# A change to a kernel

A Trainium2 kernel in raw Bass for eight cores. Each change is traced through the code before it is run; then its result is given, and at the end why.

## The inputs

From the reference program:

~~~python
D_MODEL = 1024
BATCH = 1
SEQ = 512
DEPTH = 1
N_META = 16
CHUNK = 64
PAD = CHUNK - N_META
M_HEADS = 4
R_HEADS = 4
HEAD_DIM = D_MODEL // (M_HEADS + R_HEADS)
M_WIDTH = M_HEADS * HEAD_DIM
R_WIDTH = R_HEADS * HEAD_DIM
MIX_WIDTH = M_WIDTH + R_WIDTH
PROJ_WIDTH = 4 * M_WIDTH + 4 * R_WIDTH + 2 * M_HEADS
PEER_HEADS = 8
PEER_KEYS = 128
PEER_EXPERTS = PEER_KEYS * PEER_KEYS
PEER_TOPK = 16
PEER_QDIM = 256
PEER_TOKEN_BLOCK = 256
ROPE_BASE = 10000.0
EPS = 1e-6
kernel_name = "hymba_mlstm_retnet_peer_block"
F32 = jnp.float32
_drawn_inputs = setup_inputs
def setup_inputs(seed: int = 0) -> dict:
    key = jax.random.key(seed)
    ks = jax.random.split(key, 16)
    nrm = jax.random.normal
    x = nrm(ks[0], (BATCH, SEQ, D_MODEL), F32)
    meta_tokens = nrm(ks[1], (N_META, D_MODEL), F32)
    norm1_w = 1.0 + 0.01 * nrm(ks[2], (DEPTH, D_MODEL), F32)
    w_in = nrm(ks[3], (DEPTH, D_MODEL, PROJ_WIDTH), F32) * D_MODEL ** -0.5
    i_bias = 0.1 * nrm(ks[4], (DEPTH, M_HEADS), F32)
    f_bias = jnp.linspace(3.0, 6.0, M_HEADS, dtype=F32)[None, :] + 0.01 * nrm(ks[5], (DEPTH, M_HEADS), F32)
    gate_bias = jnp.concatenate([i_bias, f_bias], axis=-1)
    m_norm_w = 1.0 + 0.01 * nrm(ks[6], (DEPTH, M_WIDTH), F32)
    r_norm_w = 1.0 + 0.01 * nrm(ks[7], (DEPTH, R_WIDTH), F32)
    w_out = nrm(ks[8], (DEPTH, MIX_WIDTH, D_MODEL), F32) * MIX_WIDTH ** -0.5
    norm2_w = 1.0 + 0.01 * nrm(ks[9], (DEPTH, D_MODEL), F32)
    peer_w_query = nrm(ks[10], (DEPTH, D_MODEL, PEER_HEADS * PEER_QDIM), F32) * D_MODEL ** -0.5
    peer_sub_keys = nrm(ks[11], (DEPTH, 2, PEER_KEYS, PEER_QDIM // 2), F32) * (PEER_QDIM // 2) ** -0.5
    peer_w_down = nrm(ks[12], (DEPTH, PEER_EXPERTS, D_MODEL), F32) * D_MODEL ** -0.5
    peer_w_up = nrm(ks[13], (DEPTH, PEER_EXPERTS, D_MODEL), F32) * PEER_HEADS ** -0.5
    final_norm_w = 1.0 + 0.01 * nrm(ks[14], (D_MODEL,), F32)
    return {"x": x, "meta_tokens": meta_tokens, "norm1_w": norm1_w, "w_in": w_in,
            "gate_bias": gate_bias, "m_norm_w": m_norm_w, "r_norm_w": r_norm_w, "w_out": w_out,
            "norm2_w": norm2_w, "peer_w_query": peer_w_query, "peer_sub_keys": peer_sub_keys,
            "peer_w_down": peer_w_down, "peer_w_up": peer_w_up, "final_norm_w": final_norm_w}
def setup_inputs(seed=0):
    import zlib
    import numpy as np
    out = dict(_drawn_inputs(seed))
    spreads = {}
    factors = {'m_norm_w': 23.843, 'r_norm_w': 41.726, 'norm2_w': 21.29, 'final_norm_w': 33.123}
    for name, (base, spread) in spreads.items():
        noise = np.random.default_rng([zlib.crc32(name.encode()), seed]).standard_normal(out[name].shape)
        drawn = base * np.exp(spread * noise) if base else spread * noise
        out[name] = __import__('jax').numpy.asarray(drawn.astype(out[name].dtype))
    for name, factor in factors.items():
        out[name] = (out[name] * factor).astype(out[name].dtype)
    return out
~~~

## The kernel

This version passes the check below. Parts that the changes do not touch are left out, as marked.

~~~python
import math
from contextlib import ExitStack
import concourse.bass as bass
from concourse import mybir
F32 = mybir.dt.float32
F32R = mybir.dt.float32r
F16 = mybir.dt.float16
BF16 = mybir.dt.bfloat16
U32 = mybir.dt.uint32
ALU = mybir.AluOpType
ACT = mybir.ActivationFunctionType
AX = mybir.AxisListType
CORES = 8
P = 128
D = 1024
KD = D // P
SEQ = 512
META = 16
PAD = 16
TOK = PAD + META + SEQ
NQ = SEQ // CORES
MH, RH = 4, 4
NH = MH + RH
HQ = MH * NQ
# ... lines 25 to 31 left out
SMALL = 32
ROWS = [SMALL, P, P, P, P]
KT = len(ROWS)
# ... lines 35 to 38 left out
FIRST_ROWS, SECOND_ROWS, THIRD_ROWS = (slice(n * SMALL, (n + 1) * SMALL) for n in range(3))
STACK = slice(0, 3 * SMALL)
BIG = slice(1, KT)
KHALF = TOK // 2
S_BANK = [4, 6]
U_BANK = [6, 2]
OWN_AT = 288
# ... lines 46 to 53 stand in the diff
G_FIRST = TOK // 2
RING = 8
B_Q = 0
B_KM = B_Q + KD + 1
B_KR_LAST = B_KM + MH
B_KR = [B_KM - 1] + list(range(B_KR_LAST, B_KR_LAST + RH - 1))
B_O = B_KR_LAST + RH - 1
B_V = B_O + KD
B_WO = B_V + NH
B_PQ = B_WO + NH
# ... lines 64 to 68 left out
C_END = C_PAST + NQ
GRING = 9
DRING = 4
# ... lines 72 to 91 stand in the diff
                      keys_in, consts_in, gate_consts, rope_in, ret_in, w_experts, out):
    ctx = ExitStack()
    with ctx:
        def sb(name, shape, dt=F32, scope=ctx):
            return scope.enter_context(nc.sbuf_tensor(name, shape, dt))
        def sem(name):
            return ctx.enter_context(nc.semaphore(name))
# ... lines 99 to 107 left out
        ident = sb("ident", [P, P])
# ... lines 109 to 111 left out
        own_rstd = sb("own_rstd", [P, 2])
# ... lines 113 to 119 left out
        wk_h, wk_l, gain2, h_res, h_gained, fgain, hg = share_place(
            "wk_place", [("wk_h", [P, 2, D], F32R), ("wk_l", [P, 2, D], F32R)],
            [(n, [P, D // 2], F32) for n in ("gain2", "h_res", "h_gained", "fgain")] + [("hg", [P, D], F32)])
        with ExitStack() as mixer_rows:
            xn_h = sb("xn_h", [P, KT, D], F32R, mixer_rows)
            with ExitStack() as region:
                x_cols = sb("x_cols", [P, KD, TOK], scope=region)
# ... lines 127 to 145 stand in the diff
        for i, slot in enumerate(PQ_SLOT):
# ... lines 147 to 153 stand in the diff
            [("gmask", [P, 2, TOPK, NQ], F32), ("diag", [P, DRING, NQ], F32), ("junk2", [P, D // 2], BF16),
             ("query_rows", [P, 2, 2 * P], F32), ("qx", [P, 2, 2 * P], F32), ("sc", [P, 2, 2, NKEY], F32)])
# ... lines 156 to 173 left out
        rope, xt2, y = share_place("rope_place", [("rope", [P, 2, TOK], F32)], [("xt2", [P, KD // 2, 2, NQ], F32), ("y", [P, NH, NQ], F32)])
        xq = sb("xq", [P, KD, NQ])
        ret = sb("ret", [P, 2, TOK])
        gb = sb("gb", [G_ROWS, 1])
# ... lines 178 to 189 left out
        ps = ctx.enter_context(nc.psum_tensor("ps", [P, 8, 512], F32))
        x_loaded = [sem(f"x_loaded{t}") for t in range(KT)]
# ... lines 192 to 194 left out
        first_loaded, wg_loaded, const_loaded, rope_loaded, ret_loaded, table_loaded = (
            sem(n) for n in ("first_loaded", "wg_loaded", "const_loaded", "rope_loaded", "ret_loaded", "table_loaded"))
# ... lines 197 to 199 left out
        q_rows_ready, q_tr = sem("q_rows_ready"), sem("q_tr")
        wv_loaded = [sem(f"wv_loaded{g}") for g in range(2)]
        w_used, k_hi, k_first, k_lo, k_done, k_turned = (sem(n) for n in ("w_used", "k_hi", "k_first", "k_lo", "k_done", "k_turned"))
        act_step, dve_step = sem("act_step"), sem("dve_step")
        nt_sum, nt_r, nt_rows, nt_hi, nt_lo, xq_ready, own_r_ready, xn_hi, xn_split = (
            sem(n) for n in ("nt_sum", "nt_r", "nt_rows", "nt_hi", "nt_lo", "xq_ready", "own_r_ready", "xn_hi", "xn_split"))
# ... lines 206 to 209 left out
        s_done, p_ready, p_turned, p_hi, p_lo, sr_done, pr_ready, pr_turned, pr_hi, pr_lo = (
            sem(n) for n in ("s_done", "p_ready", "p_turned", "p_hi", "p_lo", "sr_done", "pr_ready", "pr_turned", "pr_hi", "pr_lo"))
# ... lines 212 to 226 left out
        def tile_cols(t):
            return slice(T0[t], T0[t] + ROWS[t])
        def token_rstd(r, t):
            return rstd_rep[0:r, t, 0:1]
        def token_rstd_sq(r, t):
# ... lines 232 to 236 left out
        def pair(j):
            return slice(j * P, (j + 1) * P)
# ... lines 239 to 249 left out
        q_rows = hx[:, :, :].rearrange("p g n -> p (g n)")
        query_part = [ap[:, :, :].rearrange("p g n -> p (g n)") for ap in (hx, tmp, hsq, og)]
        def halves(ap):
# ... lines 253 to 260 stand in the diff
        def _(sp):
            def load_block(b):
                n = ring_use(b)
                if n >= RING:
                    before = RINGED[n - RING]
                    if before == B_KR[0]:
                        sp.wait_ge(k_first, 1)
                    elif before in B_KR:
                        sp.wait_ge(k_lo, B_KR.index(before))
                    else:
                        sp.wait_ge(w_used, blocks_used(before))
                sp.dma_start(raw[:, n % RING, :], w_blocks[b, :, :]).then_inc(w_loaded[n % RING], 16)
            def load_tokens(t):
                sp.dma_start(xf[0:ROWS[t], t, :], x_keys[tile_cols(t), :]).then_inc(x_loaded[t], 16)
            sp.dma_start(gain_col[:, :], gain1_in).then_inc(first_loaded, 16)
            for n in range(KD // 2):
# ... lines 277 to 294 stand in the diff
            for b in range(B_O, B_O + 3):
                load_block(b)
            sp.dma_start(head_gain[:, :, :], head_gain_in).then_inc(table_loaded, 16)
            sp.dma_start(keys_t[:, :, :], keys_in).then_inc(table_loaded, 16)
            for b in range(B_O + 3, B_V):
                load_block(b)
            sp.wait_ge(s_done, 2)
            for h in range(NH):
                sp.dma_start(wv[:, h, :], w_blocks[B_V + h, :, :]).then_inc(wv_loaded[h // MH], 16)
            sp.dma_start(h_res[:, :], x_own_in).then_inc(res_loaded, 16)
            sp.dma_start(gain2[:, :], gain2_in).then_inc(res_loaded, 16)
            sp.dma_start(fgain[:, :], final_gain).then_inc(res_loaded, 16)
            for b in range(B_WO, B_PQ):
                load_block(b)
            def load_queries(i):
                for n in range(4):
                    sp.dma_start(query_place(i)[:, n, :], w_blocks[B_PQ + 4 * i + n, :, :]).then_inc(pq_loaded[i], 16)
            sp.wait_ge(pa_done, KD // 2)
            load_queries(0)
            sp.wait_ge(w_used, blocks_used(B_V + MH - 1))
            load_queries(2)
            sp.wait_ge(pa_done, 2 * (KD // 2))
            load_queries(1)
            sp.wait_ge(w_used, blocks_used(B_WO - 1))
            load_queries(3)
            sp.wait_ge(f_dve, 1)
            sp.dma_start(out[:, 0:512], hg[0:NQ, 0:512]).then_inc(stored, 16)
            sp.wait_ge(stored, 32)
        @block.gpsimd
        def _(pool):
            def split_low(h):
                pool.wait_ge(k_hi, h + 1)
                nc.gpsimd.tensor_tensor(wk_l[:, h % 2, :], raw[:, ring_use(B_KR[h]) % RING, :], wk_h[:, h % 2, :].bitcast(F32),
                                        ALU.subtract).then_inc(k_lo, 1)
            nc.gpsimd.memset(ident[:, :], 1.0).then_inc(ident_ready, 1)
# ... lines 330 to 336 left out
            for n in range(PAIRS * TOPK):
# ... lines 338 to 342 left out
                if 2 * n == PQ_SLOT[1]:
                    pool.wait_ge(w_used, blocks_used(B_PQ + 7))
# ... lines 345 to 350 left out
        def _(act):
            own = [0]
            def link(ins):
                own[0] += 1
                ins.then_inc(act_step, 1)
                act.wait_ge(act_step, own[0])
            nc.scalar.preload_act_table_set("natural_log_exp_and_others")
            def high_cols(k):
# ... lines 359 to 362 left out
                nc.scalar.mul(xt_h[:, k, :], x_cols[:, k, :], gain_col[:, k:k + 1]).then_inc(nt_hi, 1)
            def token_sums(n):
# ... lines 365 to 371 stand in the diff
                act.wait_ge(nt_sum, KT)
                for r, ts in ((P, BIG), (SMALL, slice(0, 1))):
                    last = nc.scalar.activation(sums[0:r, ts], sums[0:r, ts], ACT.Ln, bias=EPS, scale=1.0 / D)
                link(last)
                for r, ts in ((P, BIG), (SMALL, slice(0, 1))):
                    count = ts.stop - ts.start
                    nc.scalar.activation(rstd_sq[0:r, ts], sums[0:r, ts], ACT.Exp, scale=-1.0).then_inc(nt_r, 1)
                    nc.scalar.activation(rstd_rep[0:r, ts, :], sums[0:r, ts].unsqueeze(2).broadcast_to([r, count, MH]), ACT.Exp, scale=-0.5).then_inc(nt_r, 1)
            def high_rows(n):
                t = NORM_OF[n]
                act.wait_ge(x_loaded[t], 16)
                if t == 0:
                    nc.scalar.copy(xn_h[SECOND_ROWS, t, :], xf[FIRST_ROWS, t, :])
                nc.scalar.copy(xn_h[0:ROWS[t], t, :], xf[0:ROWS[t], t, :]).then_inc(xn_hi, 1)
            def split_high(h):
                b = ring_use(B_KR[h])
                act.wait_ge(w_loaded[b % RING], 16 * (b // RING + 1))
                if h >= 2:
                    act.wait_ge(k_done, h - 1)
                nc.scalar.copy(wk_h[:, h % 2, :], raw[:, b % RING, :]).then_inc(k_hi, 1)
# ... lines 392 to 397 left out
                    act.wait_ge(wg_loaded, 16)
                    nc.scalar.copy(wg_split[:, :, 0, :], wg[:, :, :]).then_inc(wg_hi, 1)
# ... lines 400 to 417 stand in the diff
            for t in range(KT):
                bank, at = ROWS_AT[t]
                nc.scalar.copy(rstd_row[:, tile_cols(t)], ps[0:MH, bank, at:at + ROWS[t]])
            for dst, bank in ((slice(0, G_FIRST), 6), (slice(G_FIRST, TOK), 7)):
                for gate, row in ((gf, F_ROW), (gi, 0)):
# ... lines 423 to 436 stand in the diff
                act.wait_ge(qr_done, b + 1)
                nc.scalar.copy(query_part[b], ps[:, QP_BANK + b, :]).then_inc(qr_ready, 1)
            for b in range(4):
                high_qp(b)
            def decay(j):
                act.wait_ge(u_done, j + 1)
                nc.scalar.activation(halves(prob[:, j, :]), both(U_BANK[j]), ACT.Exp, bias=own_col[:, j:j + 1]).then_inc(d_exp, 1)
            act.wait_ge(u_done, 1)
            link(nc.scalar.copy(own_col[:, 0:2], ps[:, U_BANK[0] + 1, OWN_AT:OWN_AT + 2]))
# ... lines 446 to 458 stand in the diff
                for k in range(2 * b, 2 * b + 2):
                    ins = nc.scalar.mul(paT[:, g, k, :], ps[:, PX_BANKS[g][b], (k % 2) * HQ:(k % 2 + 1) * HQ], gain_col[:, k:k + 1])
                ins.then_inc(pa_ready, 1)
            def head_rstd(g):
                act.wait_ge(mean_ready, g + 1)
                for j in range(2):
                    last = nc.scalar.activation(hsq[:, g, pair(j)], hx[:, g, pair(j)], ACT.Square, bias=hstat[:, g, 1, j:j + 1],
                                                accum_out=hstat[:, g, 2, j:j + 1])
                link(last)
                link(nc.scalar.activation(hstat[:, g, 2, :], hstat[:, g, 2, :], ACT.Ln, bias=EPS, scale=1.0 / P))
                nc.scalar.activation(hstat[:, g, 3, :], hstat[:, g, 2, :], ACT.Exp, scale=-0.5).then_inc(hr_ready, 1)
# ... lines 470 to 482 stand in the diff
            head_rstd(0)
            read_weighted(1, 1)
# ... lines 485 to 489 left out
            def read_side(s):
                if s == 0:
                    act.wait_ge(side_done, 1)
                else:
                    act.wait_ge(w_used, blocks_used(B_PQ + 3))
# ... lines 495 to 498 left out
            def read_query(i):
                act.wait_ge(w_used, blocks_used(B_PQ + 4 * i + 3))
# ... lines 501 to 514 left out
            nc.scalar.activation(out_halves(junk2[:, :]), sums_of_both, ACT.Square, accum_out=sums[:, KT:KT + 1]).then_inc(h_squared, 1)
# ... lines 516 to 529 left out
            def expert_diagonal(i, k):
# ... lines 531 to 537 left out
                nc.scalar.mul(diag[:, n % DRING, :], gmask[:, i % 2, k, :], acts[:, i, k:k + 1]).then_inc(diag_ready, 1)
# ... lines 539 to 550 left out
            nc.scalar.activation(junk2[:, :], ps[:, 6, :], ACT.Square, accum_out=sums[:, KT + 2:KT + 3]).then_inc(y_squared, 1)
            act.wait_ge(y_summed, 1)
            link(nc.scalar.activation(sums[:, KT + 3:KT + 4], ps[:, 7, 0:1], ACT.Ln, bias=EPS, scale=1.0 / D))
            nc.scalar.activation(rstd[:, KT + 1:KT + 2], sums[:, KT + 3:KT + 4], ACT.Exp, scale=-0.5).then_inc(f_r, 1)
            act.wait_ge(f_dve, 1)
            nc.scalar.dma_start(out[:, 512:D], hg[NQ:P, 0:512]).then_inc(stored, 16)
        @block.vector
        def _(dve):
# ... lines 559 to 564 left out
            def link(ins):
                step(ins)
                behind()
            def low_cols(k):
                dve.wait_ge(nt_hi, k + 1)
                nc.vector.scalar_tensor_tensor(xt_l[:, k, :], x_cols[:, k, :], gain_col[:, k:k + 1], xt_h[:, k, :].bitcast(F32),
                                               ALU.mult, ALU.subtract).then_inc(nt_lo, 1)
            def low_tokens(n):
                t = NORM_OF[n]
                dve.wait_ge(xn_hi, n + 1)
                low_rows = xn_h[THIRD_ROWS, t, :] if t == 0 else xn_l[:, t, :]
                nc.vector.tensor_tensor(low_rows, xf[0:ROWS[t], t, :], xn_h[0:ROWS[t], t, :].bitcast(F32), ALU.subtract).then_inc(xn_split, 1)
            for k in range(KD):
                low_cols(k)
                if k == 1:
                    dve.wait_ge(wg_hi, 1)
                    nc.vector.tensor_tensor(wg_split[:, :, 1, :], wg[:, :, :], wg_split[:, :, 0, :].bitcast(F32), ALU.subtract).then_inc(wg_lo, 1)
            dve.wait_ge(k_hi, 1)
# ... lines 583 to 590 stand in the diff
                nc.vector.tensor_tensor(two_tiles(qp_l, b), ps[:, QP_BANK + b, :], two_tiles(qp_h, b).bitcast(F32), ALU.subtract).then_inc(qp_lo, 1)
            def turn_keys(h):
                slot = h % 2
                dve.wait_ge(k_done, h + 1)
                if h >= 2:
                    dve.wait_ge(sr_done, 1)
                src = ps[:, 2 * slot:2 * slot + 2, 0:KHALF]
                for a, b in ((high, low), (low, high)):
# ... lines 599 to 609 stand in the diff
            for dst, bank in ((slice(0, G_FIRST), 6), (slice(G_FIRST, TOK), 7)):
                for gate, row in ((gf, F_ROW), (gi, 0)):
                    part = slice(G_ROWS + row, G_ROWS + row + MH)
                    last = nc.vector.tensor_tensor(gate[:, dst], gate[:, dst], ps[part, bank, 0:dst.stop - dst.start], ALU.add)
            link(last)
            link(nc.vector.tensor_tensor(g_rows[:, 0:2, :], g_rows[:, 0:2, :], rstd_row.unsqueeze(1).broadcast_to([MH, 2, TOK]), ALU.mult))
# ... lines 616 to 628 stand in the diff
                                        rope[src, 1, OWN].unsqueeze(1).broadcast_to([P // 2, RH, NQ]), ALU.mult)
            link(nc.vector.tensor_tensor(per_head(qrot[:, :]), per_head(qT[:, 1, :]), rope[:, 0, OWN].unsqueeze(1).broadcast_to([P, RH, NQ]), ALU.mult))
            nc.vector.tensor_tensor(qrot[:, :], qrot[:, :], prob[:, 0, 0:HQ], ALU.add).then_inc(rot_ready, 1)
            past = consts[:, C_PAST:C_PAST + NQ]
            def weigh_memory(j):
                dve.wait_ge(d_exp, j + 1)
                link(nc.vector.tensor_tensor(prob[:, j, OWN], prob[:, j, OWN], past, ALU.mult))
                dve.wait_ge(s_done, j + 1)
                nc.vector.scalar_tensor_tensor(halves(prob[:, j, :]), both(S_BANK[j]), SCALE, halves(prob[:, j, :]), ALU.mult, ALU.mult,
                                               accum_out=hsum[:, j:j + 1]).then_inc(p_ready, 1)
# ... lines 639 to 652 stand in the diff
                for j in range(2):
                    values = ps[:, V_BANK[g], pair(j)]
                    scale, by = (rden[:, j:j + 1], og[:, 0, pair(j)]) if g == 0 else (1.0, consts[:, C_ONE:C_ONE + P])
                    last = nc.vector.scalar_tensor_tensor(hx[:, g, pair(j)], values, scale, by, ALU.mult, ALU.mult, accum_out=hstat[:, g, 0, j:j + 1])
                link(last)
                nc.vector.tensor_scalar(hstat[:, g, 1, :], hstat[:, g, 0, :], -1.0 / P, None, ALU.mult).then_inc(mean_ready, 1)
# ... lines 659 to 663 left out
            def head_outputs(g):
                dve.wait_ge(hr_ready, g + 1)
                behind()
                nc.vector.tensor_tensor(by_pair(tmp[:, g, :]), by_pair(tmp[:, g, :]), hstat[:, g, 3, :].unsqueeze(2).broadcast_to([P, 2, P]),
                                        ALU.mult).then_inc(yn_ready, 1)
            dve.wait_ge(ret_loaded, 16)
            weigh_retention(0)
# ... lines 671 to 676 stand in the diff
            dve.wait_ge(g_log, 1)
            nc.vector.tensor_tensor(gi, gi, rstd_row, ALU.add).then_inc(g_u, 1)
            turn_keys(3)
# ... lines 680 to 682 left out
            dve.wait_ge(floor_ready, 1)
            dve.wait_ge(p_ready, 2)
# ... lines 685 to 698 stand in the diff
            head_outputs(1)
            dve.wait_ge(res_loaded, 48)
            for half in range(2):
                if half == 0:
                    dve.wait_ge(out_first, 1)
                else:
                    dve.wait_ge(w_used, blocks_used(B_PQ - 1))
                cols = slice(half * 2 * P, (half + 1) * 2 * P)
                nc.vector.tensor_tensor(h_gained[:, cols], ps[:, OUT_BANK[half], 0:2 * P], gain2[:, cols], ALU.mult).then_inc(hg_ready, 1)
# ... lines 708 to 711 left out
            def route(i):
# ... lines 713 to 729 left out
                if i == 0:
                    nc.vector.tensor_tensor(eidx[:, 0, 0:1], topf[:, 0, 0:1], topf[:, 1, 0:1], ALU.add).then_inc(best_routed, 1)
# ... lines 732 to 750 left out
                nc.vector.tensor_tensor(dist[:, i, :], tv[:, :], tv[:, 0:1].broadcast_to([P, TOPK]), ALU.subtract).then_inc(dist_ready, 1)
                behind()
                experts(i, 1)
            def experts(i, half):
# ... lines 755 to 765 left out
                done = 1 if i == half == 0 else 0
                nc.vector.tensor_copy(eidx[:, i, half * TOP8 + done:(half + 1) * TOP8], sel[:, half, done:TOP8]).then_inc(routed, 1)
# ... lines 768 to 772 left out
            def gate_mask(i):
# ... lines 774 to 779 left out
                nc.vector.tensor_tensor(gmask[:, i % 2, :, :], consts[:, C_MASK:C_MASK + NQ].unsqueeze(1).broadcast_to(full),
                                        gates[:, i, :].unsqueeze(2).broadcast_to(full), ALU.mult).then_inc(gated, 1)
# ... lines 782 to 793 left out
            nc.vector.scalar_tensor_tensor(hg[:, 0:512], ps[:, 6, :], rstd[:, KT + 1:KT + 2], fgain[:, :], ALU.mult, ALU.mult).then_inc(f_dve, 1)
        @block.tensor
        def _(pe):
# ... lines 797 to 800 left out
            def block_of(b):
                n = ring_use(b)
                if B_V <= b < B_WO:
                    pe.wait_ge(wv_loaded[(b - B_V) // MH], 16 * MH)
                    return wv[:, b - B_V, :]
                if b >= B_PQ:
                    i, part = divmod(b - B_PQ, 4)
# ... lines 808 to 811 left out
            def own_columns_times(b0, bank, ks):
                for k in ks:
                    w = block_of(b0 + k)
                    for half in range(2):
                        ins = nc.tensor.matmul(column_tile(bank, half), xq[:, k, :], w[:, half * 512:(half + 1) * 512], start=k == 0, stop=k == KD - 1)
                    ins.then_inc(w_used, 1)
            pe.wait_ge(wg_lo, 1)
            for k in range(KD):
                pe.wait_ge(nt_lo, k + 1)
# ... lines 821 to 824 left out
            def retention_keys(h, cs=range(2)):
                pe.wait_ge(*((k_lo, h) if h else (k_first, 1)))
                if h >= 2:
                    pe.wait_ge(k_turned, h - 1)
                for c in cs:
                    cols = slice(c * KHALF, (c + 1) * KHALF)
                    for k in range(KD):
                        w = slice(k * P, (k + 1) * P)
                        ins = three(ps[:, 2 * (h % 2) + c, 0:KHALF], (wk_h[:, h % 2, w], wk_l[:, h % 2, w]), (xt_h[:, k, cols], xt_l[:, k, cols]),
                                    k == 0, k == KD - 1)
                if cs[-1] == 1:
# ... lines 836 to 841 stand in the diff
            for t in range(KT):
                r = ROWS[t]
                bank, at = ROWS_AT[t]
                nc.tensor.matmul(ps[0:MH, bank, at:at + r], rstd_rep[0:r, t, :], ident[0:r, 0:r], start=True, stop=True)
            bank, at = OWN_RSTD_AT
            last_half = slice(OWN0, OWN0 + NQ)
# ... lines 848 to 856 stand in the diff
                ins = nc.tensor.transpose(ps[:, QT_BANK, h * P:(h + 1) * P], q_rows[:, h * P:(h + 1) * P], ident[:, :])
            ins.then_inc(q_tr, 1)
            retention_keys(3, range(1, 2))
            def retention_scores(j):
                if j == 0:
                    pe.wait_ge(rot_ready, 1)
                else:
                    pe.wait_ge(k_turned, RH)
# ... lines 865 to 872 left out
            turned = [block_of(B_KM + h) for h in range(MH)]
            pe.wait_ge(q_ready, 1)
            for j in range(2):
                if j == 1:
                    pe.wait_ge(pr_ready, 1)
                for half in range(2):
                    for odd in range(2):
                        h = 2 * j + odd
                        ins = nc.tensor.matmul(column_tile(QP_BANK + 2 * j + half, odd), qT[:, 0, h * NQ:(h + 1) * NQ], turned[h][:, half * 512:(half + 1) * 512],
                                               start=True, stop=True)
# ... lines 883 to 890 stand in the diff
                    at = (k % 2) * HQ + j * P
                    part, in_part = query_part[2 * j + k // 4], slice(k % 4 * P, (k % 4 + 1) * P)
# ... lines 893 to 899 stand in the diff
                    for k in range(KD):
                        if j == c == 0 and k % 2 == 0:
                            pe.wait_ge(qp_lo, k // 2 + 1)
                        ins = three(ps[:, S_BANK[j] + c, 0:KHALF], (qp_h[:, k, pair(j)], qp_l[:, k, pair(j)]), (xt_h[:, k, cols], xt_l[:, k, cols]),
                                    k == 0, k == KD - 1)
                ins.then_inc(s_done, 1)
            def spread_gates(j):
                if j == 1:
                    pe.wait_ge(k_turned, RH)
                else:
                    pe.wait_ge(qp_lo, 4)
                    pe.wait_ge(g_u, 1)
                    for odd in range(2):
                        part = slice(odd * NQ, (odd + 1) * NQ)
                        for n in range(2):
                            at = OWN_AT + 2 * n
                            nc.tensor.matmul(ps[part, U_BANK[0] + 1, at:at + 2], own_rows[:, n, :], ident[0:MH, odd:MH:2], start=True, stop=True)
                at = TOK + 2 * j * P + NQ
# ... lines 918 to 942 stand in the diff
                        pe.wait_ge(*before[k])
                    w = slice(k * P, (k + 1) * P)
                    at = (k % 2) * HQ
                    out_ap = ps[:, PX_BANKS[g][k // 2], at:at + HQ]
                    nc.tensor.matmul(out_ap, xn_h[STACK, 0, w], p_h[STACK, 0, :], start=True, stop=False)
                    for t in range(1, KT):
# ... lines 949 to 951 left out
            def head_values(g):
# ... lines 953 to 961 left out
                ins.then_inc(w_used, MH)
            def turn_heads(g):
                pe.wait_ge(yn_ready, g + 1)
                for j in range(2):
                    ins = nc.tensor.transpose(ps[:, Y_BANK, g * HQ + j * P:g * HQ + (j + 1) * P], tmp[:, g, pair(j)], ident[:, :])
                ins.then_inc(y_tr, 1)
            def residual(bank):
# ... lines 969 to 980 stand in the diff
            weighted_tokens(1, pr_h, pr_l, range(2, KD))
            turn_heads(0)
            pe.wait_ge(res_loaded, 48)
            for group in range(2):
                for half in range(2):
                    nc.tensor.matmul(column_tile(OUT_BANK[group], half)[:, 0:2 * P], ident[:, half * NQ:(half + 1) * NQ],
                                     h_res[:, group * 2 * P:(group + 1) * 2 * P], start=True, stop=False)
            head_values(1)
            def out_rows(h, group):
# ... lines 990 to 993 left out
                if group == 1:
                    ins.then_inc(w_used, 1)
# ... lines 996 to 1014 left out
            def first_query(part, side, ks):
                pe.wait_ge(xt2_second if part else xt2_first, 1)
# ... lines 1017 to 1023 left out
            def turn_first(side):
                pe.wait_ge(query_read, side + 1)
                nc.tensor.transpose(turned_query(0, side), query_rows[:, 0, side * P:(side + 1) * P], ident[:, :]).then_inc(q_turned, 1)
            def expert_query(i):
                for part in range(2):
# ... lines 1029 to 1033 left out
                    ins.then_inc(w_used, 2)
            def turn_queries(i):
                pe.wait_ge(query_read, i + 2)
                for half in range(2):
                    nc.tensor.transpose(turned_query(i, half), query_rows[:, i % 2, half * P:(half + 1) * P], ident[:, :]).then_inc(q_turned, 1)
# ... lines 1039 to 1050 left out
            first_query(1, 1, all_k[2:]).then_inc(w_used, 4)
# ... lines 1052 to 1054 left out
            nc.tensor.matmul(ps[:, 7, 1:2], consts[:, C_MASK:C_MASK + 2 * NQ], sums[:, KT:KT + 1], start=True, stop=True).then_inc(h_summed, 1)
            for half in range(2):
                part = slice(half * NQ, (half + 1) * NQ)
                nc.tensor.matmul(ps[:, 1 - half, :], consts[part, C_MASK:C_MASK + 2 * NQ], h_gained[part, :], start=True, stop=True).then_inc(doubled, 1)
# ... lines 1059 to 1081 left out
            nc.tensor.matmul(ps[:, 7, 0:1], consts[:, C_MASK:C_MASK + 2 * NQ], sums[:, KT + 2:KT + 3], start=True, stop=True).then_inc(y_summed, 1)
def shape_constants(np):
# ... lines 1084 to 1091 left out
    ret = np.zeros((2, NQ, RH // 2, TOK), f32)
# ... lines 1093 to 1096 left out
    gate_consts, rope = [], []
# ... lines 1098 to 1109 left out
        rope.append(np.stack([np.cos(ang), sin], axis=1).astype(f32))
    return consts, ret.reshape(P, RH // 2, TOK), gate_consts, rope
def kernel(x, meta_tokens, norm1_w, w_in, gate_bias, m_norm_w, r_norm_w, w_out, norm2_w,
# ... lines 1113 to 1126 left out
    part = [w_in0[:, n * MH * P:(n + 1) * MH * P] for n in range(8)]
# ... lines 1128 to 1133 left out
    consts, ret, gate_consts, rope = shape_constants(np)
# ... lines 1135 to 1167 left out
~~~

## The check

Each version is built for the chip and then run in the instruction-level simulator with its race detector on. The run must end, and the outputs must be finite and agree with the reference within bounds. A version can fail by a data race, a semaphore race, a deadlock, NaN or inf, wrong values, a read of memory that it has not written, or a refusal by the build. The simulator fills memory that was never written with NaN and refuses most reads of bytes that still belong to an earlier tile.

## Change 1, to the kernel above

~~~diff
--- before.py
+++ after.py
@@ -46,8 +46,8 @@
 ROWS_AT = [(6, KHALF), (6, KHALF + SMALL), (7, KHALF), (5, 0), (5, P)]
 OWN_RSTD_AT = (5, 2 * P)
 R_BANK = [6, 4]
-TURN_BANK = 6
-TURN_SMALL = 4
+TURN_BANK = [6, 2]
+TURN_SMALL = [4, 5]
 NORM_OF = [KT - 1] + list(range(KT - 1))
 F_ROW = 32
 G_ROWS = 2 * F_ROW
@@ -72,20 +72,21 @@
 WARM_FROM = PH // 2 * TOPK - 8
 WARM_BANK = 5
 QP_BANK = 4
-PX_BANKS = [[2, 3, 0, 1], [5, 7, 6, 4]]
+PX_BANKS = [[1, 6, 7, 0], [2, 3, 4, 5]]
 O_BANK = 0
 Q_BANK = 4
 QT_BANK = 5
-V_BANK = [2, 1]
-Y_BANK = 3
+V_BANK = [1, 6]
+Y_BANK = 7
 OUT_BANK = [0, 2]
 FIRST_BANK = [4, 5]
-PQ_SLOT = [14, 10]
+PR_AT = 4 * D
+PQ_SLOT = [10, 14]
 def gather_at(i, k):
     return i * TOPK + k
 def blocks_used(b):
     return b + 1 if b < B_KM else b if b < B_KR_LAST else b + 1 - RH
-RINGED = [*B_KR[:3], *range(B_Q, B_Q + KD), B_KR[3], *range(B_KM, B_KM + MH), *range(B_O, B_V), *range(B_WO, B_PQ)]
+RINGED = [*B_KR[:3], *range(B_Q, B_Q + 4), B_KR[3], *range(B_Q + 4, B_Q + KD), *range(B_KM, B_KM + MH), *range(B_O, B_V), *range(B_WO, B_PQ)]
 def ring_use(b):
     return RINGED.index(b) if b in RINGED else None
 def mixer_peer_kernel(nc, x_keys, x_turned, x_own_in, w_blocks, w_gates, gate_bias, head_gain_in, gain1_in, gain2_in, final_gain,
@@ -127,19 +128,21 @@
             xn_l = sb("xn_l", [P, KT, D], F32R, mixer_rows)
             with ExitStack() as region:
                 xf = sb("xf", [P, KT, D], scope=region)
-                junk = sb("junk", [P, D], scope=region)
                 wg = sb("wg", [P, KD, G_ROWS], scope=region)
                 wg_split = sb("wg_split", [P, KD, 2, G_ROWS], F32R, region)
             with ExitStack() as region:
-                krot = sb("krot", [P, 2, TOK], scope=region)
-                pr_h = sb("pr_h", [P, KT, HQ], F32R, region)
-                pr_l = sb("pr_l", [P, KT, HQ], F32R, region)
-                kshift = sb("kshift", [P, 2, TOK], scope=region)
-                prob = sb("prob", [P, 2, TOK], scope=region)
                 with ExitStack() as inner:
                     g_rows = sb("g_rows", [MH, 5, TOK], scope=inner)
-                pm_h = sb("pm_h", [P, KT, HQ], F32R, region)
-                pm_l = sb("pm_l", [P, KT, HQ], F32R, region)
+                with ExitStack() as inner:
+                    pm_h = sb("pm_h", [P, KT, HQ], F32R, inner)
+                    pm_l = sb("pm_l", [P, KT, HQ], F32R, inner)
+                sb("behind_gates", [P, 5 * TOK], scope=region)
+                prob = sb("prob", [P, 2, TOK], scope=region)
+                sb("behind_prob", [P, PR_AT - 7 * TOK], scope=region)
+                pr_h = sb("pr_h", [P, KT, HQ], F32R, region)
+                krot = sb("krot", [P, 2, TOK], scope=region)
+                kshift = sb("kshift", [P, 2, TOK], scope=region)
+                pr_l = sb("pr_l", [P, KT, HQ], F32R, region)
         with ExitStack() as region:
             rows = sb("rows", [P, GRING, 2, D], scope=region)
         pq_early = []
@@ -147,7 +150,7 @@
             with ExitStack() as region:
                 sb(f"before_pq{i}", [P, slot, D], scope=region)
                 pq_early.append(sb(f"pq{i}", [P, 4, D], scope=region))
-        sb("row_place", [P, 2 * KT * D + max(4 * TOK + 5 * KT * HQ, 11 * TOK + 2 * KT * HQ, (KT + 2) * D + 3 * KD * G_ROWS)])
+        sb("row_place", [P, 2 * KT * D + max(PR_AT + 4 * TOK + 2 * KT * HQ, (KT + 2) * D + 3 * KD * G_ROWS)])
         qp_h, qp_l, paT, gmask, diag, junk2, query_rows, qx, sc = share_place(
             "qp_place", [("qp_h", [P, KD, HQ], F32R), ("qp_l", [P, KD, HQ], F32R)],
             [("paT", [P, 2, KD, HQ], F32)],
@@ -253,8 +256,11 @@
             return ap.rearrange("p (c n) -> p c n", c=2)
         def both(bank):
             return ps[:, bank:bank + 2, 0:KHALF]
-        turned_big = ps[:, TURN_BANK:TURN_BANK + 2, :].rearrange("p b (t n) -> p (b t) n", n=HQ)
-        turned_small = ps[FIRST_ROWS, TURN_SMALL, 0:HQ]
+        def turned_tile(g, t):
+            if t == 0:
+                return ps[FIRST_ROWS, TURN_SMALL[g], 0:HQ]
+            return ps[:, TURN_BANK[g] + (t - 1) // 2, (t - 1) % 2 * HQ:((t - 1) % 2 + 1) * HQ]
+        junk = x_cols[:, :, :].rearrange("p k t -> p (k t)")[:, 0:D]
         def two_tiles(ap, b):
             return ap[:, 2 * b:2 * b + 2, :].rearrange("p k n -> p (k n)")
         @block.sync
@@ -277,18 +283,18 @@
                 sp.dma_start(x_cols[:, 2 * n:2 * n + 2, :], x_turned[:, 2 * n:2 * n + 2, :]).then_inc(xt_loaded[n], 16)
                 if n == 0:
                     sp.dma_start(wg[:, :, :], w_gates).then_inc(wg_loaded, 16)
+                if n == 2:
+                    load_block(B_KR[0])
             sp.dma_start(gb[:, :], gate_bias).then_inc(gb_loaded, 16)
-            load_block(B_KR[0])
             load_block(B_KR[1])
+            sp.dma_start(rope[:, :, :], rope_in).then_inc(rope_loaded, 16)
+            load_block(B_KR[2])
             sp.dma_start(consts[:, :], consts_in).then_inc(const_loaded, 16)
             sp.dma_start(gconst[:, :], gate_consts).then_inc(const_loaded, 16)
             for t in NORM_OF:
                 load_tokens(t)
-            sp.dma_start(rope[:, :, :], rope_in).then_inc(rope_loaded, 16)
-            load_block(B_KR[2])
-            for b in range(B_Q, B_Q + KD):
+            for b in (*range(B_Q, B_Q + 4), B_KR[3], *range(B_Q + 4, B_Q + KD)):
                 load_block(b)
-            load_block(B_KR[3])
             sp.dma_start(ret[:, :, :], ret_in).then_inc(ret_loaded, 16)
             for b in range(B_KM, B_KM + MH):
                 load_block(b)
@@ -365,7 +371,10 @@
                 t = NORM_OF[n]
                 r = ROWS[t]
                 act.wait_ge(x_loaded[t], 16)
-                if n >= 1:
+                if n == 0:
+                    act.wait_ge(nt_hi, KD)
+                    act.wait_ge(nt_lo, KD)
+                else:
                     act.wait_ge(nt_sum, n)
                 nc.scalar.activation(junk[0:r, :], xf[0:r, t, :], ACT.Square, accum_out=sums[0:r, t:t + 1]).then_inc(nt_sum, 1)
             def token_rstds():
@@ -400,18 +409,18 @@
             split_high(0)
             split_high(1)
             token_sums(0)
+            high_rows(0)
             token_sums(1)
-            high_rows(0)
-            token_sums(2)
+            split_high(2)
             high_rows(1)
-            token_sums(3)
-            token_sums(4)
+            for n in range(2, KT):
+                token_sums(n)
+                high_rows(n)
             token_rstds()
-            for n in range(2, KT):
-                high_rows(n)
-            split_high(2)
+            split_high(3)
             gi, gf, gt, rstd_row = (g_rows[:, n, :] for n in (0, 1, 2, 4))
             act.wait_ge(nt_rows, 1)
+            act.wait_ge(xn_split, KT)
             bank, at = OWN_RSTD_AT
             nc.scalar.copy(own_rstd[:, 0:1], ps[:, bank, at:at + 1]).then_inc(own_r_ready, 1)
             nc.scalar.activation(own_rstd[:, 1:2], ps[:, bank, at:at + 1], ACT.Copy, scale=-1.0).then_inc(own_r_ready, 1)
@@ -423,14 +432,13 @@
                     part = slice(row, row + MH)
                     last = nc.scalar.copy(gate[:, dst], ps[part, bank, 0:dst.stop - dst.start])
             last.then_inc(g_hi, 1)
+            act.wait_ge(own_r_ready, 2)
+            act.wait_ge(w_used, KD)
+            nc.scalar.mul(q_rows, ps[:, Q_BANK, :], own_rstd[:, 0:1]).then_inc(q_rows_ready, 1)
             act.wait_ge(g_an, 1)
             link(nc.scalar.activation(gt, gt, ACT.Exp))
             nc.scalar.activation(gt, gt, ACT.Ln, bias=1.0).then_inc(g_ln, 1)
             nc.scalar.activation(rstd_row, rstd_row, ACT.Ln).then_inc(g_log, 1)
-            act.wait_ge(own_r_ready, 2)
-            act.wait_ge(w_used, KD)
-            nc.scalar.mul(q_rows, ps[:, Q_BANK, :], own_rstd[:, 0:1]).then_inc(q_rows_ready, 1)
-            split_high(3)
             act.wait_ge(q_tr, 1)
             nc.scalar.copy(qT[:, :, :].rearrange("p g (h q) -> p h g q", q=NQ), ps[:, QT_BANK, :].rearrange("p (h g q) -> p h g q", g=2, q=NQ)).then_inc(q_ready, 1)
             for b in range(4):
@@ -446,13 +454,12 @@
             nc.scalar.activation(own_col[:, 2:4], ps[:, U_BANK[0] + 1, OWN_AT + 2:OWN_AT + 4], ACT.Exp, scale=-1.0).then_inc(floor_ready, 1)
             decay(0)
             decay(1)
-            def high_probs(dst, turned, done, weight):
+            def high_probs(g, dst, turned, done, weight):
                 act.wait_ge(turned, 1)
                 for t in range(1, KT):
-                    ins = nc.scalar.mul(dst[:, t, :], turned_big[:, t - 1, :], weight(P, t))
-                ins.then_inc(done, 1)
+                    nc.scalar.mul(dst[:, t, :], turned_tile(g, t), weight(P, t)).then_inc(done, 1)
                 for part in (THIRD_ROWS, FIRST_ROWS):
-                    ins = nc.scalar.mul(dst[part, 0, :], turned_small, weight(SMALL, 0))
+                    ins = nc.scalar.mul(dst[part, 0, :], turned_tile(g, 0), weight(SMALL, 0))
                 ins.then_inc(done, 1)
             def read_weighted(g, b):
                 act.wait_ge(pa_done, 4 * g + b + 1)
@@ -470,13 +477,13 @@
             def read_heads(g):
                 act.wait_ge(y_tr, g + 1)
                 nc.scalar.copy(y[:, g * MH:(g + 1) * MH, :].rearrange("p h q -> p (h q)"), ps[:, Y_BANK, g * HQ:(g + 1) * HQ]).then_inc(y_ready, 1)
+            high_probs(0, pm_h, p_turned, p_hi, token_rstd)
             act.wait_ge(w_used, blocks_used(B_V - 1))
             nc.scalar.activation(og[:, :, :].rearrange("p g n -> p (g n)"), ps[:, O_BANK, :], ACT.Exp, scale=own_rstd[:, 1:2])
             nc.scalar.mul(tmp[:, 1, :], ps[:, O_BANK, HQ:2 * HQ], own_rstd[:, 0:1]).then_inc(o_ready, 1)
-            high_probs(pm_h, p_turned, p_hi, token_rstd)
+            high_probs(1, pr_h, pr_turned, pr_hi, token_rstd_sq)
             read_weighted(0, 0)
             read_weighted(0, 1)
-            high_probs(pr_h, pr_turned, pr_hi, token_rstd_sq)
             read_weighted(0, 2)
             read_weighted(0, 3)
             read_weighted(1, 0)
@@ -583,8 +590,6 @@
             nc.vector.tensor_tensor(wk_l[:, 0, :], raw[:, ring_use(B_KR[0]) % RING, :], wk_h[:, 0, :].bitcast(F32), ALU.subtract).then_inc(k_first, 1)
             dve.wait_ge(nt_lo, KD)
             nc.vector.tensor_tensor(xq[:, :, :], xt_h[:, :, OWN].bitcast(F32), xt_l[:, :, OWN].bitcast(F32), ALU.add).then_inc(xq_ready, 1)
-            for n in range(KT):
-                low_tokens(n)
             low, high = slice(0, P // 2), slice(P // 2, P)
             def low_qp(b):
                 dve.wait_ge(qp_hi, b + 1)
@@ -599,11 +604,15 @@
                     nc.vector.tensor_tensor(halves(kshift[b, slot, :]), src[a], halves(rope[a, 1, :]), ALU.mult)
                 link(nc.vector.tensor_tensor(halves(krot[:, slot, :]), src, halves(rope[:, 0, :]), ALU.mult))
                 nc.vector.tensor_tensor(krot[:, slot, :], krot[:, slot, :], kshift[:, slot, :], ALU.add).then_inc(k_turned, 1)
+            dve.wait_ge(rope_loaded, 16)
+            turn_keys(0)
+            for n in range(3):
+                low_tokens(n)
+            turn_keys(1)
+            for n in range(3, KT):
+                low_tokens(n)
             gi, gf, gt, one, rstd_row = (g_rows[:, n, :] for n in range(5))
             live = gconst[:, 0:TOK]
-            dve.wait_ge(rope_loaded, 16)
-            dve.wait_ge(xn_split, KT)
-            turn_keys(0)
             dve.wait_ge(g_hi, 1)
             dve.wait_ge(gb_loaded, 16)
             dve.wait_ge(const_loaded, 32)
@@ -616,13 +625,10 @@
             link(nc.vector.tensor_scalar(gf, gf, gb[F_ROW:F_ROW + MH, :], None, ALU.add))
             nc.vector.scalar_tensor_tensor(gt, gf, -1.0, gf, ALU.mult, ALU.min).then_inc(g_an, 1)
             link(nc.vector.memset(one, 1.0))
-            turn_keys(1)
             dve.wait_ge(g_ln, 1)
             link(nc.vector.scalar_tensor_tensor(gf, gf, 0.0, gt, ALU.min, ALU.subtract))
             link(nc.vector.tensor_tensor(gf, gf, live, ALU.mult))
             link(nc.vector.tensor_tensor_scan(gt, one, gf, 0.0, ALU.mult, ALU.add))
-            link(nc.vector.scalar_tensor_tensor(gi, gi, gb[0:MH, :], gt, ALU.add, ALU.subtract))
-            link(nc.vector.tensor_tensor(gi, gi, live, ALU.mult))
             dve.wait_ge(q_ready, 1)
             for src, dst in ((high, low), (low, high)):
                 nc.vector.tensor_tensor(per_head(prob[dst, 0, 0:HQ]), per_head(qT[src, 1, :]),
@@ -639,14 +645,14 @@
             def weigh_retention(j):
                 dve.wait_ge(sr_done, j + 1)
                 nc.vector.scalar_tensor_tensor(halves(ret[:, j, :]), both(R_BANK[j]), SCALE, halves(ret[:, j, :]), ALU.mult, ALU.mult).then_inc(pr_ready, 1)
-            def low_probs(dst_h, dst_l, done_h, done_l, weight):
-                dve.wait_ge(done_h, 1)
+            def low_probs(g, dst_h, dst_l, done_h, done_l, weight):
                 for t in range(1, KT):
-                    ins = nc.vector.scalar_tensor_tensor(dst_l[:, t, :], turned_big[:, t - 1, :], weight(P, t), dst_h[:, t, :].bitcast(F32),
-                                                         ALU.mult, ALU.subtract)
-                ins.then_inc(done_l, 1)
-                dve.wait_ge(done_h, 2)
-                nc.vector.scalar_tensor_tensor(dst_h[SECOND_ROWS, 0, :], turned_small, weight(SMALL, 0), dst_h[FIRST_ROWS, 0, :].bitcast(F32),
+                    if t % 2 == 1:
+                        dve.wait_ge(done_h, t + 1)
+                    nc.vector.scalar_tensor_tensor(dst_l[:, t, :], turned_tile(g, t), weight(P, t), dst_h[:, t, :].bitcast(F32),
+                                                   ALU.mult, ALU.subtract).then_inc(done_l, 1)
+                dve.wait_ge(done_h, KT)
+                nc.vector.scalar_tensor_tensor(dst_h[SECOND_ROWS, 0, :], turned_tile(g, 0), weight(SMALL, 0), dst_h[FIRST_ROWS, 0, :].bitcast(F32),
                                                ALU.mult, ALU.subtract).then_inc(done_l, 1)
             def head_sums(g):
                 dve.wait_ge(w_used, blocks_used(B_V + MH * (g + 1) - 1))
@@ -671,6 +677,8 @@
             turn_keys(2)
             for b in range(4):
                 low_qp(b)
+            link(nc.vector.scalar_tensor_tensor(gi, gi, gb[0:MH, :], gt, ALU.add, ALU.subtract))
+            link(nc.vector.tensor_tensor(gi, gi, live, ALU.mult))
             link(nc.vector.tensor_tensor_scan(gf, one, gi, 0.0, ALU.mult, ALU.max))
             nc.vector.tensor_scalar(own_rows[:, 0, :], gf[:, OWN], -1.0, None, ALU.mult)
             nc.vector.tensor_tensor(own_rows[:, 1, :], gf[:, OWN], gt[:, OWN], ALU.add)
@@ -685,14 +693,14 @@
             link(nc.vector.scalar_tensor_tensor(hden[:, :], hsum[:, :], -1.0, hsum[:, :], ALU.mult, ALU.max))
             link(nc.vector.tensor_tensor(hden[:, :], hden[:, :], own_col[:, 2:4], ALU.max))
             link(nc.vector.reciprocal(rden[:, :], hden[:, :]))
-            low_probs(pm_h, pm_l, p_hi, p_lo, token_rstd)
+            low_probs(0, pm_h, pm_l, p_hi, p_lo, token_rstd)
             dve.wait_ge(table_loaded, 32)
             dve.wait_ge(o_ready, 1)
             link(nc.vector.tensor_scalar(og[:, :, :], og[:, :, :], 1.0, None, ALU.add))
             link(nc.vector.reciprocal(og[:, :, :], og[:, :, :]))
             link(nc.vector.tensor_tensor(og[:, 1, :], og[:, 1, :], tmp[:, 1, :], ALU.mult))
             link(nc.vector.tensor_tensor(og[:, 1, :], og[:, 1, :], head_gain[:, 1, :], ALU.mult))
-            low_probs(pr_h, pr_l, pr_hi, pr_lo, token_rstd_sq)
+            low_probs(1, pr_h, pr_l, pr_hi, pr_lo, token_rstd_sq)
             head_sums(0)
             head_outputs(0)
             head_sums(1)
@@ -836,6 +844,7 @@
                     ins.then_inc(k_done, 1)
             retention_keys(0)
             retention_keys(1)
+            retention_keys(2)
             pe.wait_ge(ident_ready, 3)
             pe.wait_ge(nt_r, 4)
             pe.wait_ge(const_loaded, 32)
@@ -848,9 +857,7 @@
             nc.tensor.matmul(ps[:, bank, at:at + 1], consts[last_half, C_MASK:C_MASK + 2 * NQ], rstd_rep[last_half, KT - 1, 0:1],
                              start=True, stop=True).then_inc(nt_rows, 1)
             pe.wait_ge(xq_ready, 1)
-            own_columns_times(B_Q, Q_BANK, range(0, 4))
-            retention_keys(2)
-            own_columns_times(B_Q, Q_BANK, range(4, KD))
+            own_columns_times(B_Q, Q_BANK, range(KD))
             retention_keys(3, range(0, 1))
             pe.wait_ge(q_rows_ready, 1)
             for h in range(MH):
@@ -883,8 +890,6 @@
                     ins.then_inc(qr_done, 1)
             pe.wait_ge(qr_done, 4)
             pe.sem_inc(w_used, MH)
-            pe.wait_ge(k_turned, 3)
-            own_columns_times(B_O, O_BANK, range(0, 2))
             pe.wait_ge(qr_ready, 4)
             for k in range(KD):
                 for j in range(2):
@@ -893,7 +898,8 @@
                     ins = nc.tensor.transpose(ps[:, QP_BANK + k // 2, at:at + P], part[:, in_part], ident[:, :])
                 if k % 2 == 1:
                     ins.then_inc(qp_done, 1)
-            own_columns_times(B_O, O_BANK, range(2, 3))
+            pe.wait_ge(k_turned, 3)
+            own_columns_times(B_O, O_BANK, range(0, 3))
             def memory_scores(j):
                 for c in range(2):
                     cols = slice(c * KHALF, (c + 1) * KHALF)
@@ -918,25 +924,27 @@
                 for c in range(2):
                     ins = nc.tensor.matmul(ps[:, U_BANK[j] + c, 0:KHALF], gconst[:, at:at + P], g_rows[:, 0, c * KHALF:(c + 1) * KHALF], start=True, stop=True)
                 ins.then_inc(u_done, 1)
-            def turn_probs(rows_of, turned_done):
-                for t in range(KT):
+            def turn_probs(g, rows_of, turned_done):
+                for t in (*range(1, KT), 0):
                     for j in range(2):
-                        out_ap = turned_small[:, pair(j)] if t == 0 else turned_big[:, t - 1, pair(j)]
-                        ins = nc.tensor.transpose(out_ap, rows_of[:, j, tile_cols(t)], ident[:, :])
+                        ins = nc.tensor.transpose(turned_tile(g, t)[:, pair(j)], rows_of[:, j, tile_cols(t)], ident[:, :])
                 ins.then_inc(turned_done, 1)
             pe.wait_ge(const_loaded, 32)
             memory_scores(0)
             spread_gates(0)
-            own_columns_times(B_O, O_BANK, range(3, 5))
+            own_columns_times(B_O, O_BANK, range(3, 4))
+            spread_gates(1)
+            own_columns_times(B_O, O_BANK, range(4, 5))
             pe.wait_ge(d_exp, 1)
             memory_scores(1)
-            spread_gates(1)
             pe.wait_ge(p_ready, 1)
             retention_scores(1)
-            own_columns_times(B_O, O_BANK, range(5, KD))
+            own_columns_times(B_O, O_BANK, range(5, 6))
             pe.wait_ge(p_ready, 2)
             pe.wait_ge(pr_ready, 2)
-            turn_probs(prob, p_turned)
+            turn_probs(0, prob, p_turned)
+            turn_probs(1, ret, pr_turned)
+            own_columns_times(B_O, O_BANK, range(6, KD))
             def weighted_tokens(g, p_h, p_l, ks, before={}):
                 for k in ks:
                     if k in before:
@@ -969,12 +977,11 @@
                 for half in range(2):
                     nc.tensor.matmul(column_tile(bank, half), ident[:, half * NQ:(half + 1) * NQ], h_res[:, :], start=True, stop=False)
             pe.wait_ge(xn_split, KT)
-            pe.wait_ge(p_lo, 2)
+            pe.wait_ge(p_lo, KT)
             weighted_tokens(0, pm_h, pm_l, range(KD // 2))
-            turn_probs(ret, pr_turned)
             pe.wait_ge(o_ready, 1)
             weighted_tokens(0, pm_h, pm_l, range(KD // 2, KD))
-            pe.wait_ge(pr_lo, 2)
+            pe.wait_ge(pr_lo, KT)
             weighted_tokens(1, pr_h, pr_l, range(2))
             pe.wait_ge(o_ready, 1)
             head_values(0)
~~~

### Trace

1. The diff in order.
- Constants: `TURN_BANK=[6,2]`, `TURN_SMALL=[4,5]`, `PX_BANKS=[[1,6,7,0],[2,3,4,5]]`, `V_BANK=[1,6]`, `Y_BANK=7`, `PR_AT=4096`, `PQ_SLOT=[10,14]`; `RINGED` takes `B_KR[3]` after Q3.
- Layout: `junk` tensor gone; `pm_h`/`pm_l` lie over `g_rows`; `prob`, `pr_h`, `krot`, `kshift`, `pr_l` move; `row_place` resized.
- `turned_tile(g, t)` replaces two views; `junk` becomes a view of `x_cols`.
- SP: KR0, KR2 and rope earlier; KR3 between Q3 and Q4.
- ACT: sums, `high_rows`, `split_high(2)`, `split_high(3)` and `q_rows` reordered; `high_probs` increments per tile.
- DVE: `turn_keys(0)`, `turn_keys(1)` before parts of `low_tokens`; `gi` steps later; `low_probs` waits in pairs.
- PE: `retention_keys(2)` earlier, O columns regrouped, `spread_gates(1)` earlier, both `turn_probs` together, waits on `p_lo`/`pr_lo` become KT.

2. Layout, in floats. `mixer_rows` holds `xn_h` at 0..5120 and `xn_l` at 5120..10240; the later regions start at 10240. Relative to that: `xf` 0..5120, `wg` ..5632, `wg_split` ..6656. New: `g_rows` 0..2720, `pm_h` 0..1280, `pm_l` ..2560, `prob` 2720..3808, `pr_h` 4096..5376, `krot` ..6464, `kshift` ..7552, `pr_l` ..8832. `row_place` takes max(4096+2176+2560=8832, 8704), which fits. Growth is 128 floats, 512 B; the full total cannot be formed.

3. Does the new `junk` damage live data? It is `x_cols` 0..1024, the bytes of `xn_l[:, 0, :]`. `token_sums(0)` waits `nt_hi` and `nt_lo` at KD=8, so both readers of `x_cols` have finished. `low_tokens` sends t=0 to `xn_h[THIRD_ROWS, ...]`, and `weighted_tokens` reads the stack for tile 0 and then `range(1, KT)`. Tile 0 of `xn_l` is unused. Successive junk writes wait `nt_sum`. The other `xn_l` tiles follow `xn_hi`, which is behind those same waits.

4. Does early `turn_keys(0)` overwrite something? `krot` and `kshift` cover `wg` and `wg_split`, and no byte of `xf`. It waits `k_done` 1; PE issues the gate loop before `retention_keys(0)`, and matmuls complete in order as the Trainium skill's TensorE page states. `wg` was read before `wg_hi` and `wg_lo`. The body of the gate loop is left out, but its wait heads it.

5. DVE dropped `wait_ge(xn_split, KT)`. Who guards `g_rows` over `xf` tiles 0 to 2? ACT now has `act.wait_ge(xn_split, KT)` before its first `g_rows` write, and DVE enters through `g_hi`. `prob` is first written after `q_ready`, later still. `xn_split` 5 needs `xn_hi` 5, so ACT's row reads are done, and `nt_sum` KT covers the squares.

6. Ring positions: KR0..2 = 0..2, Q0..3 = 3..6, KR3 = 7, Q4..7 = 8..11, KM = 12..15, O = 16..23, WO = 24..31. SP issues in that order. Q4 waits `k_first` 1, Q5 `k_lo` 1, Q6 `k_lo` 2, Q7 `w_used` 1, KM3 `k_lo` 3, O4 `w_used` 9, O7 `w_used` 12, WO7 the use of O7. `split_high(3)` waits slot 7 at 16, a load with no ring wait. Every slot is reloaded after its last reader.

7. Can the new order deadlock? ACT `split_high(2)` needs `k_done` 1. PE `retention_keys(2)` needs `k_lo` 2, which Pool gives after `k_hi` 3, and `k_turned` 1 from DVE before any `low_tokens`. DVE `low_tokens(0..2)` need `xn_hi` 1..3; none waits for a later PE step. `turn_keys(1)` needs `k_done` 2, which needs only `k_lo` 1. ACT `split_high(3)` needs `k_done` 2. PE then reaches `nt_rows`. `q_rows` on ACT waits `w_used` 8, which Q7 permits after Q0. DVE waits `g_ln` meanwhile, yet PE's Q columns need nothing from it. `retention_keys(3)` needs `k_turned` 2, already issued. The chain advances.

8. Deferred `gi`: nothing writes `gt` between the scan that fills it and the `gi` steps, and `gf` is next overwritten by the later scan. Each new step is linked. `own_rows` and `g_u` come after. Values are unchanged.

9. O columns use bank 0 after `k_turned` 3, so keys(2) in banks 0 and 1 are read. `turn_keys(2)` needs `sr_done` 1; the body of `retention_scores` is left out, but its call for j=0 is followed by the visible `pr_ready` 1 wait, so it is issued earlier.

10. Score banks. `spread_gates(1)` writes 2,3 after `k_turned` 4. `memory_scores(1)` writes 6,7 after `d_exp` 1; ACT reads `own_col` and the floor from bank 7 before `decay(0)`. `retention_scores(1)` writes 4,5 after `p_ready` 1. `turn_probs(0)` writes 6,7,4 and `turn_probs(1)` writes 2,3,5: `p_ready` 2 follows `d_exp` 2 (2,3 read) and S1 read; `pr_ready` 2 clears 4,5.

11. Do ACT and DVE collide in the turned banks? Tiles 1,2 share one bank, 3,4 the next. DVE at t=1 waits `done_h` 2, at t=3 waits 4, and for the small tile 5. ACT gives 4+1=5. So DVE enters a bank after ACT has left it. PE's g=1 and O writes use 2,3,5,0, away from 6,7,4.
`p_lo` totals 4+1=5, matching KT. `pm_h` over `g_rows` is written after `p_turned`, behind both gate spreads on PE and DVE's `own_rows`.

12. Weighted sums, group 0: bank 1 is free, 6 and 7 are free by `p_lo` 5, and bank 0 (k=6,7) waits `o_ready`. The even group is complete before the odd group's start clears that bank's bits. Group 1: 2..5 free after `pr_lo` 5. `V_BANK` 1 and `Y_BANK` 7 were read into `paT` before the values of heads 0 can be formed; `head_values` waits are left out, though its operand requires this.

13. `OUT_BANK[1]=2` is now also `PX_BANKS[1][0]`. Could residual matmuls overwrite it before `read_weighted(1, 0)`? ACT issues `read_weighted(1, 0)` ahead of `head_rstd(0)`; that gives `hr_ready` 1, DVE gives `yn_ready` 1, and `turn_heads(0)` waits it before the residual. ACT is strict FIFO, so the read precedes.

14. Query slots. `pq0` covers 10240..14336, meaning `pm_*` and `prob`; it loads after `pa_done` 4. `pq1` covers `pr_h`, `krot`, `kshift` and part of `pr_l`, loading after `pa_done` 8. Gathers 5 and 6 reuse `pq0`; the wait for `B_PQ + 7` now falls at n=7. `eidx[:, 0, 0:1]` needs both sides' `topf`, hence query 0 has consumed `pq0` before it exists. Pool's lines 338 to 342 are left out; a gather needs its index. Gather 7 has the explicit wait.

15. Weighing: no fault found. The riskiest access is the residual into bank 2, closed by `pe.wait_ge(yn_ready, g + 1)`; next is `junk` over `x_cols`, closed by `act.wait_ge(nt_lo, KD)`. The remaining doubt lies in left-out late bank users. The forecast is a pass.

Verdict before the run: it passes the check (chance of passing: 84 in 100).

### Result

The version passed the check. It also gave the right result on a Trainium2 chip.

## Why change 1 passed

A near version failed with a data race:

~~~text
RaceCondition: Single-core race (core 0)
WRITE(x_cols) without proper synchronization with prior op READ(x_cols) which is DVE instruction #1, but this WRITE is only synchronized with DVE instructions through #0.
Prior Instruction I-994 : DVE TensorScalarPtr wait:S[nt_hi]>=1 out=[dt.float32r@xt_l_set:[[4352, 128], [1, 544]]] in=[dt.float32@x_cols_set:[[4352, 128], [1, 544]], dt.float32@gain_col_set:[[8, 128], [1, 1]], dt.float32@xt_h_set:[[4352, 128], [1, 544]]] op0=AluOpType.mult reverse0=False op1=AluOpType.subtract reverse1=False apply_transpose=False is_tensor_scalar_addr=False is_scalar_tensor_tensor=True is_tensor_tensor_scan=False negate_second_output=False  update:S[nt_lo]++1
[cut]
~~~

From that version to this one:

~~~diff
--- before.py
+++ after.py
@@ -77,5 +77,5 @@
 Q_BANK = 4
 QT_BANK = 5
-V_BANK = [6, 1]
+V_BANK = [1, 6]
 Y_BANK = 7
 OUT_BANK = [0, 2]
@@ -372,5 +372,8 @@
                 r = ROWS[t]
                 act.wait_ge(x_loaded[t], 16)
-                if n >= 1:
+                if n == 0:
+                    act.wait_ge(nt_hi, KD)
+                    act.wait_ge(nt_lo, KD)
+                else:
                     act.wait_ge(nt_sum, n)
                 nc.scalar.activation(junk[0:r, :], xf[0:r, t, :], ACT.Square, accum_out=sums[0:r, t:t + 1]).then_inc(nt_sum, 1)
@@ -645,5 +648,6 @@
             def low_probs(g, dst_h, dst_l, done_h, done_l, weight):
                 for t in range(1, KT):
-                    dve.wait_ge(done_h, t)
+                    if t % 2 == 1:
+                        dve.wait_ge(done_h, t + 1)
                     nc.vector.scalar_tensor_tensor(dst_l[:, t, :], turned_tile(g, t), weight(P, t), dst_h[:, t, :].bitcast(F32),
                                                    ALU.mult, ALU.subtract).then_inc(done_l, 1)
~~~

The easiest break is the new `junk`, which is no longer a tensor of its own. It is the first 1024 floats per partition of `x_cols`: all 544 columns of k=0 and 480 of k=1. `token_sums(0)` on ACT overwrites them, while `low_cols` on DVE reads `x_cols[:, k, :]` to form `xt_l`.

In this version ACT first runs `act.wait_ge(nt_hi, KD)` and `act.wait_ge(nt_lo, KD)`. The second covers all 8 DVE reads, since each increments `nt_lo` on completion. Later junk writes are chained by `nt_sum`.

The near version had only `if n >= 1: act.wait_ge(nt_sum, n)`, so n=0 had no such wait. Its message names a WRITE of `x_cols` against the DVE read that waits `S[nt_hi]>=1` and updates `nt_lo`, which is `low_cols(0)`. The writer is cut off; it is likely the Square into `junk`. The rule, an unordered write after read on two engines, comes from the message.

The near version also let DVE enter a turned bank one tile behind ACT. Tiles 1 and 2 share a bank, and the PSUM page makes ACT and DVE in one bank and quadrant a collision. `dve.wait_ge(done_h, t + 1)` on odd t prevents it. That the near version would collide there is not run: the message shows only `x_cols`.

The trace in hindsight. The forecast was right. Step 3 decided it: it asked whether `junk` damages live `x_cols` and closed that with the KD waits on `nt_hi` and `nt_lo`, the very lines the near version lacks. Step 11 closed the shared turned banks with the waits at 2, 4 and 5. The offsets in steps 2 and 14, the ring positions in step 6 and the growth of 128 floats (512 B) recount correctly. Steps 4, 9, 12 and 14 rested partly on left-out lines: the gate loop, the `retention_scores` body, the `head_values` waits and Pool's gather waits. The pass settles those doubts for the checker, and the chip run gave the right result.

To carry over. When a scratch output is moved onto a tensor that another engine reads, check that its first write waits for that engine's last read, because a chain that starts at the second write leaves the first one open.
